# A change to a kernel

A Trainium2 kernel in Tile for eight cores. Each change is traced through the code before it is run; then its result is given, and at the end why.

## The inputs

From the reference program:

~~~python
D_MODEL = 2048
BATCH = 1
SEQ = 256
DEPTH = 1
ATT_WIDTH = D_MODEL // 2
ATT_HEAD_DIM = 64
ATT_HEADS = ATT_WIDTH // ATT_HEAD_DIM
ATT_KV_HEADS = 4
ATT_KV_WIDTH = ATT_KV_HEADS * ATT_HEAD_DIM
WINDOW = 128
ATT_BLOCK = 128
ML_WIDTH = D_MODEL // 2
ML_HEADS = 4
ML_HEAD_DIM = ML_WIDTH // ML_HEADS
ML_CHUNK = 64
CONV_WIDTH = 4
F_BIAS_LO = 3.0
F_BIAS_HI = 6.0
N_BRANCHES = 2
PEER_HEADS = 8
N_KEYS = 128
N_EXPERTS = N_KEYS * N_KEYS
PEER_KEY_DIM = 128
PEER_TOPK_HALF = 16
PEER_TOPK = 16
PEER_TOKEN_BLOCK = 128
EPS = 1e-6
NEG_INF = -1e30
IN_SIZES = (ATT_WIDTH, ATT_KV_WIDTH, ATT_KV_WIDTH,
            ML_WIDTH, ML_WIDTH, ML_WIDTH, ML_WIDTH, ML_HEADS, ML_HEADS,
            N_BRANCHES * D_MODEL)
IN_WIDTH = sum(IN_SIZES)
F_OFFSET = ATT_WIDTH + 2 * ATT_KV_WIDTH + 4 * ML_WIDTH + ML_HEADS
kernel_name = "hybrid_swa_mlstm_peer_block"
_drawn_inputs = setup_float32
def setup_float32(seed: int = 0) -> dict:
    key = jax.random.key(0)
    ks = jax.random.split(key, 20)
    f32 = jnp.float32
    def nrm(k, shape, scale):
        return jax.random.normal(k, shape, f32) * scale
    Dp = DEPTH
    b_in = nrm(ks[3], (Dp, IN_WIDTH), 0.02)
    b_in = b_in.at[:, F_OFFSET:F_OFFSET + ML_HEADS].add(jnp.linspace(F_BIAS_LO, F_BIAS_HI, ML_HEADS))
    return {
        "x": nrm(ks[0], (BATCH, SEQ, D_MODEL), 1.0),
        "norm_mix_g": 1.0 + nrm(ks[1], (Dp, D_MODEL), 0.02),
        "w_in": nrm(ks[2], (Dp, D_MODEL, IN_WIDTH), D_MODEL ** -0.5),
        "b_in": b_in,
        "conv_w": nrm(ks[4], (Dp, CONV_WIDTH, 2 * ML_WIDTH), CONV_WIDTH ** -0.5),
        "conv_b": nrm(ks[5], (Dp, 2 * ML_WIDTH), 0.02),
        "q_norm_g": 1.0 + nrm(ks[6], (Dp, ATT_HEAD_DIM), 0.02),
        "k_norm_g": 1.0 + nrm(ks[7], (Dp, ATT_HEAD_DIM), 0.02),
        "sinks": nrm(ks[8], (Dp, ATT_HEADS), 0.5),
        "ml_norm_g": 1.0 + nrm(ks[9], (Dp, ML_WIDTH), 0.02),
        "w_proj_att": nrm(ks[10], (Dp, ATT_WIDTH, D_MODEL), ATT_WIDTH ** -0.5),
        "w_proj_ml": nrm(ks[11], (Dp, ML_WIDTH, D_MODEL), ML_WIDTH ** -0.5),
        "w_out": nrm(ks[12], (Dp, D_MODEL, D_MODEL), D_MODEL ** -0.5),
        "norm_ffn_g": 1.0 + nrm(ks[13], (Dp, D_MODEL), 0.02),
        "w_peer_q": nrm(ks[14], (Dp, D_MODEL, PEER_HEADS * 2 * PEER_KEY_DIM), D_MODEL ** -0.5),
        "peer_keys": nrm(ks[15], (Dp, PEER_HEADS, 2, N_KEYS, PEER_KEY_DIM), PEER_KEY_DIM ** -0.5),
        "peer_u": nrm(ks[16], (Dp, N_EXPERTS, D_MODEL), D_MODEL ** -0.5),
        "peer_v": nrm(ks[17], (Dp, N_EXPERTS, D_MODEL), PEER_HEADS ** -0.5),
    }
def setup_float32(seed=0):
    import zlib
    import numpy as np
    out = dict(_drawn_inputs(seed))
    spreads = {}
    factors = {'norm_mix_g': 2.693,
     'conv_b': 36.402,
     'q_norm_g': 6.733,
     'k_norm_g': 6.597,
     'sinks': 143.628,
     'ml_norm_g': 15.082,
     'norm_ffn_g': 13.741}
    for name, (base, spread) in spreads.items():
        noise = np.random.default_rng([zlib.crc32(name.encode()), seed]).standard_normal(out[name].shape)
        drawn = base * np.exp(spread * noise) if base else spread * noise
        out[name] = __import__('jax').numpy.asarray(drawn.astype(out[name].dtype))
    for name, factor in factors.items():
        out[name] = (out[name] * factor).astype(out[name].dtype)
    return out
def setup_inputs():
    return {k: jnp.asarray(v).astype(jnp.bfloat16) for k, v in setup_float32(0).items()}
~~~

## The kernel

This version passes the check below. Parts that the changes do not touch are left out, as marked.

~~~python
import numpy as np
import concourse.bass as bass
import concourse.tile as tile
from concourse import mybir
from concourse.libnrt import get_dma_mask_from_physical
from concourse.replica_groups import get_cc_xor_peer_info
F32 = mybir.dt.float32
F16 = mybir.dt.float16
BF = mybir.dt.bfloat16
U32 = mybir.dt.uint32
A = mybir.AluOpType
ACT = mybir.ActivationFunctionType
AX = mybir.AxisListType
EIGHT = ("core_a", "core_b", "hbm")
GROUPS = [list(range(8))]
# ... lines 16 to 30 left out
def kernel(tc: tile.TileContext, ins: dict, outs: list) -> None:
    nc = tc.nc
    V, S, G, T, D = nc.vector, nc.scalar, nc.gpsimd, nc.tensor, nc.sync
    out = outs[0]
    x = ins["x"][0]
    w_in = ins["w_in"][0]
    b_in = ins["b_in"]
    pid = D.partition_id()
    head = pid // 2
    S_pid = S.partition_id()
    S_head = S_pid // 2
# ... lines 42 to 47 stand in the diff
        sel_np[c, c // 2] = 1.0
        sel_np[c, 4 + c // 2] = 1.0
        half_np[c, c % 2] = 1.0
    tab_d = nc.inline_tensor(np.concatenate([sel_np, half_np], axis=1), name="core_tab")
    ET = mybir.EngineType
    with (
        tc.sbuf_pool(name="keep", bufs=1) as kp,
        tc.psum_pool(name="pm", bufs=4) as pm,
        tc.psum_pool(name="pt", bufs=2) as pt,
        tc.psum_pool(name="pu", bufs=2) as pu,
    ):
        def sb(shape, dt, name, tag=None):
            return kp.tile(shape, dt, name=name, tag=tag or name)
        def bank(name):
            return pm.tile([128, 512], F32, name=name, tag="bank")
        identb = sb([128, 128], BF, "identb")
        V.memset(identb[:], 1.0)
        G.affine_select(out=identb[:], in_=identb[:], pattern=[[-1, 128]], compare_op=A.is_equal,
# ... lines 66 to 78 left out
        pcol = sb([128, 12], F32, "pcol")
        lcol = sb([128, 8], F32, "lcol")
# ... lines 81 to 85 left out
        def se(shape, dt, name, tag=None):
            return ep.tile(shape, dt, name=name, tag=tag or name)
        def after(inst, gate):
            if gate is not None:
                tc.add_manual_dep(inst.ins, gate.ins.name,
                                  mybir.DependencyInfo(mybir.DependencyClass.Sync, mybir.DependencyReason.DATA),
                                  reason="paced load")
        def wload(dst, c0, n, q=D, a=0, b=16):
            return q.dma_start(out=dst, in_=w_in[a * 128:b * 128, bass.ds(c0, n)].rearrange("(k p) c -> p k c", p=128))
        def u_load(e, gate=None):
            after(D.dma_start(out=uT[e][:].rearrange("p k f -> p (k f)"),
                              in_=ins["peer_u"][0, e * 128:(e + 1) * 128, :]), gate)
        def u_flip(e, act_only=False, halves=(0, 1)):
            for hf in halves:
                ps = (pu if hf == 0 else pm).tile([128, 8, 128], BF, name="ups", tag="up" if hf == 0 else "bank")
                for k in range(8):
                    g_ = T.transpose(ps[:, k, :], uT[e][:, hf * 8 + k, :], identb[:])
                if hf == 0 and not act_only:
                    V.tensor_copy(uT[e][:, 0:8, :], ps[:])
                else:
                    S.copy(uT[e][:, hf * 8:(hf + 1) * 8, :], ps[:])
            return g_
        ms = tc.manual_schedule(engines={ET.PE, ET.Activation, ET.SP, ET.DVE})
        ms.__enter__()
        ms_pool = tc.manual_schedule(engines={ET.Pool})
        ms_pool.__enter__()
        xTr = se([128, 16, 256], BF, "xTr", "x_e1")
        for a, b in ((0, 12), (12, 16)):
            D.dma_start_transpose(out=xTr[:, a:b, :], in_=x[:, a * 128:b * 128])
# ... lines 115 to 118 left out
        cw = ins["conv_w"][0]
        def rows(q, dst, src):
            q.dma_start(out=dst, in_=src.rearrange("(k p) -> k p", p=128))
        rows(S, grow[:], ins["norm_mix_g"][0])
        for m in range(2):
            S.dma_start(out=prow[m * 4:4 + m * 4, :], in_=cw[:, bass.ds(m * 128 + S_qk, 128)])
# ... lines 125 to 138 stand in the diff
        G.dma_start(out=tab[:], in_=tab_d[bass.ds(G_pid, 1), :].partition_broadcast(128))
        sel = tab[:, 0:8]
        hsel = tab[:, 8:10]
# ... lines 142 to 152 stand in the diff
        inv_d = se([128, 512], BF, "inv_d")
        V.memset(inv_d[:], 1.0 / 2048.0)
        epsc = se([128, 1], F32, "epsc")
        V.memset(epsc[:], EPS)
        warm = pu.tile([128, 512], F32, name="warm", tag="up")
        for _ in range(11):
            T.matmul(warm[:], lhsT=inv_d[:, 0:128], rhs=inv_d[:], start=True, stop=True)
        def columns(dst, src, n):
            pps = pt.tile([128, n], BF, name="pps", tag="tp")
            T.transpose(pps[:], src[:], identb[0:n, 0:n])
            V.tensor_copy(dst[:], pps[:])
        gcol = se([128, 16], F32, "gcol")
        pss = bank("pss")
        for a, b, e in ((0, 1, V), (1, 2, S), (2, 5, V), (5, 7, S), (7, 10, V), (10, 12, S), (12, 14, V), (14, 15, S), (15, 16, V)):
            if e is V:
                V.tensor_tensor(out=xsq[:, a:b, :], in0=xTr[:, a:b, :], in1=xTr[:, a:b, :], op=A.mult)
            else:
                S.activation(xsq[:, a:b, :], xTr[:, a:b, :], ACT.Square)
            for k in range(a, b):
                T.matmul(pss[:, 0:256], lhsT=inv_d[:, 0:128], rhs=xsq[:, k, :], start=k == 0, stop=k == 15)
                if k == 8:
                    gps_ = pt.tile([128, 16], BF, name="pps", tag="tp")
                    T.transpose(gps_[:], grow[:], identb[0:16, 0:16])
                    pps_ = pt.tile([128, 12], BF, name="pps", tag="tp")
                    T.transpose(pps_[:], prow[:], identb[0:12, 0:12])
        V.tensor_copy(gcol[:], gps_[:])
        V.tensor_copy(pcol[:], pps_[:])
        rbx = se([128, 256], F32, "rbx")
        S.activation(rbx[:], pss[:, 0:256], ACT.Abs_reciprocal_sqrt, bias=epsc[:])
        xT = se([128, 16, 256], F16, "xT")
        xr = se([128, 9, 256], F32, "xr", "w_e")
        nx = 0
        for k in range(16):
            if k % 2 == 1 or k == 8:
                (G if k in (3, 7, 11, 15) else V).tensor_tensor(out=xr[:, nx, :], in0=xTr[:, k, :], in1=rbx[:], op=A.mult)
                S.activation(xT[:, k, :], xr[:, nx, :], ACT.Copy, scale=gcol[:, k:k + 1])
                nx += 1
# ... lines 190 to 201 stand in the diff
        diag = se([128, 8, 128], F16, "diag")
        for i in range(8):
            (G if i < 4 else V).tensor_scalar(out=diag[:, i, :], in0=identb[:], scalar1=pcol[:, i:i + 1], scalar2=None, op0=A.mult)
        ones1 = se([128, 128], BF, "ones1")
        V.memset(ones1[:], 1.0)
        qkps = [bank("qkps") for m in range(2)]
        qk_mms = []
        for k in range(16):
# ... lines 210 to 217 stand in the diff
        identf = sb([128, 128], F32, "identf")
        for t_ in (identh, identf):
            G.memset(t_[:], 1.0)
            G.affine_select(out=t_[:], in_=t_[:], pattern=[[-1, 128]], compare_op=A.is_equal,
                            fill=0.0, base=0, channel_multiplier=1)
        trih = sb([128, 256], F16, "trih")
        G.memset(trih[:], 1.0)
        G.affine_select(out=trih[:, 0:128], in_=trih[:, 0:128], pattern=[[1, 128]], compare_op=A.is_ge,
                        fill=0.0, base=0, channel_multiplier=-1)
        ntrih = sb([128, 256], F16, "ntrih")
        V.tensor_scalar(out=ntrih[:], in0=trih[:], scalar1=-1.0, scalar2=None, op0=A.mult)
        ninf = sb([128, 1], F32, "ninf")
        G.memset(ninf[:], -3e38)
        mbig = sb([128, 256], F32, "mbig")
        G.memset(mbig[:], 0.0)
        G.affine_select(out=mbig[:, 0:128], in_=mbig[:, 0:128], pattern=[[1, 128]], compare_op=A.is_ge,
                        fill=1e30, base=0, channel_multiplier=-1)
        wg0 = se([128, 16, 256], BF, "wg0", "w_b")
# ... lines 236 to 242 stand in the diff
        rr3 = se([128, 2, 3], F32, "rr3")
        gqs = se([128, 64], F32, "gqs")
        gks = se([128, 64], F32, "gks")
        ift = se([128, 2, 8], F32, "ift")
        snk = se([128, 2], F32, "snk")
# ... lines 248 to 250 left out
        atps, atqs = {}, {}
        def att_mm2(t, a, b):
            if a > 0:
                atps[t] = bank("atps")
            else:
                atqs[t] = pu.tile([128, 512], F32, name="atqs", tag="up")
            ps = atps[t] if a > 0 else atqs[t]
# ... lines 258 to 267 stand in the diff
        def att_sq(t):
            S.activation(sq3[:, t, 0:128], atqs[t][:, 0:128], ACT.Square, scale=0.125)
        def att_rms(t):
            V.tensor_reduce(out=ss3[:, t, :], in_=sq3[:, t, :].rearrange("p (h d) -> p h d", d=64), axis=AX.X, op=A.add)
# ... lines 272 to 282 stand in the diff
        ifh = se([128, 2, 2], F16, "ifh")
        def split16(dst, src):
            V.tensor_copy(dst[:, 0, :], src)
            V.tensor_tensor(out=dst[:, 1, :], in0=src, in1=dst[:, 0, :], op=A.subtract)
        att_proj(0)
        pc = pu.tile([128, 512], F32, name="cvps", tag="up")
        for m in range(2):
# ... lines 290 to 298 stand in the diff
        S.activation(nf[:], nf[:], ACT.Ln, bias=1.0)
        split16(ifh, iff[:, :, 0])
        V.tensor_scalar(out=gqs[:], in0=gqk[:, 0, :], scalar1=0.125, scalar2=None, op0=A.mult)
# ... lines 302 to 317 stand in the diff
            h = arm.logical % 2
            me = arm.pa.phys
# ... lines 320 to 331 stand in the diff
        mattn = sb([128, 2, 256], BF, "mattn")
        G.memset(mattn[:], 0.0)
        for h in range(2):
            G.affine_select(out=mattn[:, h, 0:128], in_=mattn[:, h, 0:128], pattern=[[1, 128]],
                            compare_op=A.is_gt, fill=NEG, base=0, channel_multiplier=-1)
            G.affine_select(out=mattn[:, h, 128:256], in_=mattn[:, h, 128:256], pattern=[[-1, 128]],
                            compare_op=A.is_ge, fill=NEG, base=0, channel_multiplier=1)
        onesh = sb([128, 128], F16, "onesh")
        G.memset(onesh[:], 1.0)
        onesb = sb([128, 128], BF, "onesb")
        G.memset(onesb[:], 1.0)
        onesf = sb([128, 128], F32, "onesf")
        G.memset(onesf[:], 1.0)
        iota2 = sb([128, 128, 2], F16, "iota2")
        G.iota(iota2[:], pattern=[[1, 128], [0, 2]], base=0, channel_multiplier=0,
               allow_small_or_imprecise_dtypes=True)
        iota16 = sb([128, 16], F16, "iota16")
        G.iota(iota16[:], pattern=[[1, 16]], base=0, channel_multiplier=0,
               allow_small_or_imprecise_dtypes=True)
        phalf = sb([128, 8], F32, "phalf")
        G.memset(phalf[:], -0.5)
        ms_pool.__exit__(None, None, None)
        rows(D, lrow[0:1, :], b_in[0, bass.ds(4608 + pid * 128, 128)])
        rows(D, lrow[1:3, :], b_in[0, bass.ds(5640 + pid * 256, 256)])
# ... lines 356 to 385 stand in the diff
        atmp = se([128, 2, 128], F32, "atmp")
        for t in range(2):
            V.scalar_tensor_tensor(out=atmp[:, t, :], in0=pF[:, t * 128:128 + t * 128], scalar=1.0, in1=identf[:],
                                   op0=A.mult, op1=A.mult, accum_out=acol[:, t:t + 1])
        Dm = se([128, 384], F32, "Dm")
        V.scalar_tensor_tensor(out=Dm[:, 0:256], in0=cb[:], scalar=acol[:, 0:1], in1=mbig[:], op0=A.subtract, op1=A.max)
# ... lines 392 to 402 stand in the diff
        att_sq(0)
        S.activation(em[:], em[:], ACT.Exp, scale=-1.0)
        att_rms(0)
        Sc = se([128, 384], F16, "Sc")
        V.scalar_tensor_tensor(out=Sc[:], in0=pS[:, 0:384], scalar=1.0 / 16.0, in1=Dm[:], op0=A.mult, op1=A.mult)
        att_mm2(1, 0, 128)
        att_sq(1)
        att_qk(0)
# ... lines 411 to 418 stand in the diff
        S.activation(rr3[:, 1, :], rr3[:, 1, :], ACT.Exp, scale=-0.5)
        nsnk = se([128, 2], F32, "nsnk")
# ... lines 421 to 431 stand in the diff
        T.matmul(pD[:, 256:512], lhsT=onesb[:], rhs=sqn[:, 0:256], start=True, stop=False)
        T.matmul(pD[:, 256:512], lhsT=onesb[:], rhs=sqn[:, 256:512], start=False, stop=True)
        hn = se([128, 256], F32, "hn")
        hn2 = se([128, 256], F32, "hn2")
        dd = se([128, 256], F32, "dd")
        R = se([128, 256], F32, "R")
        so = se([128, 256], F32, "so")
# ... lines 439 to 441 left out
        for t in range(2):
            ps = pt.tile([128, 3, 128], F16, name="qkt", tag="tp")
            T.transpose(ps[:, 0, :], qd[:, t, :], identh[:])
            for h in range(2):
                T.transpose(ps[:, 1 + h, :], kd[:, t, h, :], identh[:])
# ... lines 447 to 467 stand in the diff
            nk = 128 if t == 0 else 256
            mo = 128 if t == 0 else 0
            ps = scp[t] = bank("sps")
            for h in range(2):
                o_ = ps[:, h * nk:(h + 1) * nk]
                T.matmul(o_, lhsT=identb[:], rhs=mattn[:, h, mo:256], start=True, stop=False)
                T.matmul(o_, lhsT=qT[:, t * 128:(t + 1) * 128],
                         rhs=kT[:, h, 0:nk], start=False, stop=True)
        def att_max(t):
# ... lines 477 to 482 left out
            V.tensor_tensor(out=es[:], in0=snk[:], in1=mx[:], op=A.add)
        def att_exp(t):
# ... lines 485 to 488 left out
            for h in range(2):
                S.activation(pe_[:, h, 0:nk], ps[:, h * nk:(h + 1) * nk], ACT.Exp, bias=mx[:, h:h + 1], accum_out=z[:, h:h + 1])
            S.activation(es[:], es[:], ACT.Exp)
        def att_norm(t):
            nk = 128 if t == 0 else 256
            z = zs[t]
            V.tensor_tensor(out=z[:], in0=z[:], in1=ess[t][:], op=A.add)
# ... lines 496 to 498 left out
        def att_out(t):
            nkt = 1 + t
            pT_ps = pt.tile([128, 4, 128], F16, name="pT_ps", tag="tp")
            pT = se([128, 4, 128], F16, f"pT{t}")
            for h in range(2):
                for j in range(nkt):
                    T.transpose(pT_ps[:, h * nkt + j, :], pn[t][:, h, j * 128:(j + 1) * 128], identh[:])
            V.tensor_copy(pT[:, 0:2 * nkt, :], pT_ps[:, 0:2 * nkt, :])
            return pT
        def att_av(t, pT):
# ... lines 509 to 523 stand in the diff
        att_exp(0)
        V.tensor_scalar(out=hn[:], in0=pN[:, 0:256], scalar1=hsel[:, 0:1], scalar2=None, op0=A.mult)
# ... lines 526 to 538 stand in the diff
        S.copy(send1[:, 0, :], pav[:, 0:256])
        V.scalar_tensor_tensor(out=send1[:, 1, :], in0=hn2[:], scalar=lcol[:, 5:6], in1=R[:], op0=A.mult, op1=A.mult)
        with nc.allow_low_precision(reason="a sum with one nonzero term"):
            V.tensor_reduce(out=fold[:], in_=identb[:].rearrange("p (r q) -> p q r", r=8), axis=AX.X, op=A.add)
        V.tensor_scalar(out=owner[:], in0=hsel, scalar1=tab[:, 3:4], scalar2=None, op0=A.mult)
        gbh = se([128, 4], F32, "gbh")
        V.tensor_scalar(out=gbh[:], in0=lcol[:, 1:5], scalar1=0.5, scalar2=None, op0=A.mult)
# ... lines 546 to 550 left out
        V.tensor_scalar(out=sd[:], in0=r1[:], scalar1=1.0, scalar2=None, op0=A.add)
        V.reciprocal(sd[:], sd[:])
        V.tensor_tensor(out=scol[:], in0=sd[:], in1=r1[:], op=A.mult)
        V.tensor_scalar(out=sbc[:], in0=rbx[:], scalar1=1.0, scalar2=None, op0=A.add)
        V.reciprocal(sbc[:], sbc[:])
        V.tensor_tensor(out=sbc[:], in0=sbc[:], in1=rbx[:], op=A.mult)
        e1 = se([128, 8, 2, 256], F16, "e1", "x_e1")
        with tc.collective(replica_groups=GROUPS, shared_outs=[e1[:]], sems=1) as cc:
# ... lines 559 to 565 stand in the diff
        def gate_tanh(j, src):
# ... lines 567 to 575 stand in the diff
        ns = [0, 0, 0]
        def merge(m):
            c_ = slice(m * 256, (m + 1) * 256)
            pA = bank("pA")
            pM = bank("pM")
            for k in range(8):
                T.matmul(pA[:, 0:256], lhsT=wpa[:, k, m * 128:(m + 1) * 128], rhs=e1[:, k, 0, :], start=k == 0, stop=k == 7)
            V.scalar_tensor_tensor(out=mg1[:, c_], in0=gt[:, m, :], scalar=1.0, in1=pA[:, 0:256], op0=A.add, op1=A.mult)
            for k in range(8):
                g_ = T.matmul(pM[:, 0:256], lhsT=wpm[:, k, m * 128:(m + 1) * 128], rhs=e1[:, k, 1, :], start=k == 0, stop=k == 7)
            V.scalar_tensor_tensor(out=mg2[:, c_], in0=gt[:, 2 + m, :], scalar=1.0, in1=pM[:, 0:256], op0=A.add, op1=A.mult)
            V.tensor_tensor(out=send2[:, m, :], in0=mg1[:, c_], in1=mg2[:, c_], op=A.add)
        e2 = se([128, 2, 8, 256], F16, "e2", "x_e2")
        with tc.collective(replica_groups=GROUPS, shared_outs=[e2[:]], sems=2) as cc:
            for m in range(2):
                merge(m)
                ns[m] = cc.remote_dma_broadcast_einops(e2[:, m], send2[:, m, :], remote_sem=cc.sems[m], repeat="R p f -> S p R f")
            sent = cc.last_trigger
            for m in range(2):
                cc.wait_inc(cc.sems[m], ns[m], acquire=[e2[:, m]])
        pxo = pt.tile([128, 4, 128], BF, name="pxo", tag="tp")
# ... lines 597 to 599 left out
        S.copy(xownT[:].rearrange("p m (t q) -> p (m t) q", t=2), pxo[:])
        u_flip(0)
        gate = u_flip(1)
        u_load(2, gate)
        u_load(3)
        keys = se([128, 2, 128], BF, "keys")
        D.dma_start(out=keys[:], in_=ins["peer_keys"][0, 0].rearrange("c n k -> n c k"))
        pO2 = [bank(f"pO2{m}") for m in range(2)]
# ... lines 608 to 615 left out
        for m in range(2):
            V.scalar_tensor_tensor(out=x2[:, m, :], in0=pO2[m][:, 0:256], scalar=0.5, in1=xownT[:, m, :], op0=A.mult, op1=A.add)
            V.scalar_tensor_tensor(out=send3[:, m * 256:(m + 1) * 256], in0=x2[:, m, :], scalar=lcol[:, 6 + m:7 + m], in1=sbc[:],
                                   op0=A.mult, op1=A.mult)
        for m in range(2):
            V.tensor_tensor(out=zt[:, m, :], in0=x2[:, m, :], in1=sbc[:], op=A.mult)
            S.activation(sqz[:, m, :], zt[:, m, :], ACT.Square)
        pq = bank("pq")
        u_flip(2)
        u_flip(3)
        pkT = pt.tile([128, 2, 128], BF, name="pkT", tag="tp")
        for c in range(2):
            T.transpose(pkT[:, c, :], keys[:, c, :], identb[:])
        S.copy(keysT[:], pkT[:])
        with tc.collective(replica_groups=GROUPS, shared_outs=[yall[:], ysum[:]], sems=3) as cc:
            for m in range(2):
                ns[m] = cc.remote_dma_broadcast_einops(yall[:, m], send3[:, m * 256:(m + 1) * 256], remote_sem=cc.sems[m],
# ... lines 633 to 639 left out
            ns[2] = cc.remote_dma_broadcast_einops(ysum[:], send3[:, 512:516], remote_sem=cc.sems[2], repeat="R p f -> S p R f")
            sent = cc.last_trigger
            for m in range(2):
                cc.wait_inc(cc.sems[m], ns[m], acquire=[yall[:, m]])
            cc.wait_inc(cc.sems[2], ns[2], acquire=[ysum[:]])
        D.dma_start_transpose(out=uA[:], in_=ins["peer_u"][0, 512:1152, :])
        D.dma_start_transpose(out=uB[:], in_=ins["peer_u"][0, 1152:2048, :])
# ... lines 647 to 652 left out
        def v_load(n, gate=None):
            q, b = n // 4, n % 4
            after(D.dma_start(out=vt[:, 4 * b:4 * b + 4, q * 512:(q + 1) * 512],
                              in_=ins["peer_v"][0, b * 512:(b + 1) * 512, q * 512:(q + 1) * 512].rearrange("(i p) f -> p i f", p=128)), gate)
# ... lines 657 to 660 left out
        V.tensor_reduce(out=ss4[:], in_=ysum[:].rearrange("p r t -> p t r"), axis=AX.X, op=A.add)
        V.tensor_tensor(out=ss2[:], in0=ss4[:, 0:2], in1=ss4[:, 2:4], op=A.add)
        V.scalar_tensor_tensor(out=se2[:], in0=scol[:], scalar=EPS, in1=scol[:], op0=A.mult, op1=A.mult)
        V.scalar_tensor_tensor(out=ss2[:], in0=ss2[:], scalar=1.0 / 8.0, in1=se2[:], op0=A.mult, op1=A.add)
        G.tensor_tensor(out=r2[:], in0=ss2[:], in1=phalf[:, 0:2], op=A.pow)
        r2h = sl([128, 2], F32, "r2h")
        V.tensor_scalar(out=r2h[:], in0=r2[:], scalar1=0.5, scalar2=None, op0=A.mult)
        rdg = sl([128, 2, 128], F16, "rdg")
        prb = bank("prb")
        for t in range(2):
            V.tensor_scalar(out=rdg[:, t, :], in0=identh[:], scalar1=r2[:, t:t + 1], scalar2=None, op0=A.mult)
        qpT = sl([128, 2, 256], F16, "qpT")
        gate = None
        pqp = [bank("pqp") for c in range(2)]
# ... lines 675 to 682 left out
        for c in range(2):
            S.copy(qpT[:, c, :], pqp[c][:, 0:256])
# ... lines 685 to 687 left out
        for m in range(2):
            for r in range(0, 8, 2):
                V.tensor_tensor(out=xs[:, m, r:r + 2, :], in0=yall[:, m, r:r + 2, :],
                                in1=rbc[:].unsqueeze(1).to_broadcast([128, 2, 256]), op=A.mult)
        def scores():
            psc = bank("psc")
# ... lines 694 to 697 left out
            for t in range(2):
                S.copy(sc[:, 2 * t:2 * t + 2, :].rearrange("p a n -> p (a n)"), psc[:, t * 256:(t + 1) * 256])
# ... lines 700 to 716 left out
        def topk():
# ... lines 718 to 723 left out
            for t in range(2):
                V.tensor_tensor(out=cand[:, t, :].rearrange("p (a b) -> p a b", b=16),
                                in0=tv[:, 2 * t, :].unsqueeze(2).to_broadcast([128, 16, 16]),
                                in1=tv[:, 2 * t + 1, :].unsqueeze(1).to_broadcast([128, 16, 16]), op=A.add)
# ... lines 728 to 734 left out
            for t in range(2):
                S.activation(ge[:, t, :], cv[:, t, :], ACT.Tanh, bias=nmx[:, t:t + 1], scale=r2h[:, t:t + 1])
# ... lines 737 to 746 left out
            V.tensor_scalar(out=gd[:], in0=ge[:], scalar1=-1.0, scalar2=1.0, op0=A.mult, op1=A.add)
            V.tensor_tensor(out=eq[:], in0=paf[:].rearrange("p t c k -> p (t c) k").unsqueeze(3).to_broadcast([128, 4, 16, 16]),
                            in1=iota16[:].unsqueeze(1).unsqueeze(1).to_broadcast([128, 4, 16, 16]), op=A.is_equal)
            V.reciprocal(gd[:], gd[:])
            V.tensor_tensor(out=eq[:], in0=eq[:], in1=tif[:].unsqueeze(2).to_broadcast([128, 4, 16, 16]), op=A.mult)
            for t in range(2):
                V.scalar_tensor_tensor(out=ge[:, t, :], in0=ge[:, t, :], scalar=1.0, in1=gd[:, t, :], op0=A.add, op1=A.mult,
                                       accum_out=zg[:, t:t + 1])
            with nc.allow_low_precision(reason="a sum with one nonzero integer below 128"):
                for t in range(2):
                    V.tensor_reduce(out=pk[:, t, 0:2, :], in_=eq[:, 2 * t:2 * t + 2], axis=AX.X, op=A.add)
# ... lines 758 to 766 left out
        def route():
            ppk = pt.tile([16, 3, 256], F16, name="ppk", tag="tp")
            for t in range(2):
                for c in range(3):
                    T.transpose(ppk[:, c, t * 128:(t + 1) * 128], pk[:, t, c, :], identh[:])
            send4 = sl([16, 8, 3, 32], F16, "send4")
            V.tensor_copy(send4[:].rearrange("p s c f -> p c s f"), ppk[:].rearrange("p c (s f) -> p c s f", f=32))
            with tc.collective(replica_groups=GROUPS, shared_outs=[ijg[:]], sems=1) as cc:
                n = cc.remote_dma_broadcast_einops(ijg[:].rearrange("p c f -> p (c f)"), send4[:].rearrange("p s c f -> p s (c f)"),
                                                   remote_sem=cc.sems[0], rearrange="R p S f -> S (R p) f")
                cc.wait_inc(cc.sems[0], n, acquire=[ijg[:]])
# ... lines 778 to 780 left out
        def col2(c, a, b):
            return ijg[:, c, 2 * a:2 * b].rearrange("p (a b) -> p a b", b=2).unsqueeze(2).to_broadcast([128, b - a, 128, 2])
        def hot(a, b):
            io = iota2[:].unsqueeze(1).to_broadcast([128, b - a, 128, 2])
# ... lines 785 to 787 left out
        def w_mm(q):
            pw = pu.tile([128, 4, 128], F32, name="pw", tag="up")
# ... lines 790 to 792 left out
            (V.tensor_copy if q == 7 else S.copy)(Ws[:, :, :, q * 4:q * 4 + 4].rearrange("p s i t -> p t (s i)"), pw[:])
        x2t = sl([128, 2, 256], F32, "x2t")
        x2r = []
        def x2_rows():
# ... lines 797 to 803 left out
            for t in range(2):
                dst = x2r[t][:].rearrange("p (r f) -> p r f", r=8)
                with tc.collective(replica_groups=GROUPS, shared_outs=[dst], sems=1) as cc:
                    n = cc.remote_dma_broadcast_einops(dst, x2t[:, t, :], remote_sem=cc.sems[0], rearrange="R (S p) f -> S p R f")
                    cc.wait_inc(cc.sems[0], n, acquire=[dst])
        def w_send():
            with tc.collective(replica_groups=GROUPS, shared_outs=[Wt[:]], sems=1) as cc:
                n = cc.remote_dma_broadcast_einops(Wt[:].rearrange("p s i t -> p s (i t)"), Ws[:].rearrange("p s i t -> p s (i t)"),
                                                   remote_sem=cc.sems[0], rearrange="R p S f -> S p R f")
                cc.wait_inc(cc.sems[0], n, acquire=[Wt[:]])
# ... lines 814 to 823 left out
        for i in range(16):
            ps = bank("aps")
            gate = None
            for k in range(16):
                g_ = T.matmul(ps[:, 0:256], lhsT=uT[i][:, 2 * (k % 8) + k // 8, :], rhs=xs[:, k // 8, k % 8, :],
                              start=k == 0, stop=k == 15)
                gate = gate or g_
# ... lines 831 to 862 left out
        def scatter(cc, j, t, a, b):
            return cc.remote_dma_broadcast_einops(oR[t][:, a:b], oT[t][:, a:b], remote_sem=cc.sems[j],
                                                  rearrange="R (S p) f -> S (R p) f")
        def gather(cc, j, t, a, b):
            return cc.remote_dma_broadcast_einops(fall[t][:, a:b], fin[t][:, a:b], remote_sem=cc.sems[j],
# ... lines 868 to 885 left out
        with tc.collective(replica_groups=GROUPS, shared_outs=[oR[0][:]], sems=1) as cc:
            n = scatter(cc, 0, 0, 0, 2048)
            cc.wait_inc(cc.sems[0], n, acquire=[oR[0][:]])
        down(1, 0, {10: chunk(0, 0), 14: chunk(0, 1)})
        down(1, 1, {2: chunk(0, 2), 6: chunk(0, 3)})
        with tc.collective(replica_groups=GROUPS, shared_outs=[fall[0], oR[1][:, 0:1024]], sems=2) as cc:
            n = gather(cc, 0, 0, 0, 2048)
            n2 = scatter(cc, 1, 1, 0, 1024)
            cc.wait_inc(cc.sems[0], n, acquire=[fall[0]])
            store(0, 0, 2048)
            cc.wait_inc(cc.sems[1], n2, acquire=[oR[1][:, 0:1024]])
# ... lines 897 to 912 left out
        def gather_block(cc, j):
            c, n = BLOCKS[j]
            return cc.remote_dma_broadcast_einops(part[j][:], oT[1][:, c:c + n], remote_sem=cc.sems[j + 2], repeat="R p f -> S p R f")
# ... lines 916 to 923 left out
        with tc.collective(replica_groups=GROUPS, shared_outs=[fall[1][:], oR[1][:, 1024:1664], part[0][:], part[1][:]], sems=5) as cc:
# ... lines 925 to 928 left out
            cc.wait_inc(cc.sems[0], nA, acquire=[fall[1][:, 0:1024]])
            store(1, 0, 1024)
            cc.wait_inc(cc.sems[1], nB, acquire=[oR[1][:, 1024:1664]])
# ... lines 932 to 935 left out
            cc.wait_inc(cc.sems[2], n0, acquire=[part[0][:]])
            sum_block(0)
            cc.wait_inc(cc.sems[3], n1, acquire=[part[1][:]])
            sum_block(1)
            cc.wait_inc(cc.sems[4], nC, acquire=[fall[1][:, 1024:1664]])
# ... lines 941 to 943 left out
~~~

## The check

Each version is built for the chip and then run in the instruction-level simulator with its race detector on. The run must end, and the outputs must be finite and agree with the reference within bounds. A version can fail by a data race, a semaphore race, a deadlock, NaN or inf, wrong values, a read of memory that it has not written, or a refusal by the build. The simulator fills memory that was never written with NaN and refuses most reads of bytes that still belong to an earlier tile. Tile gives a tile its slot at its first write; tiles of one tag take their slots in the order in which the code first writes them, while other ready work may be reordered; a deadlock over slots is found when the kernel is built. The race detector takes semaphore waits and drains, with what follows from them, as order. Queue order serves between TensorE's matmuls and transposes, except in the row-tile case below; on another engine it does not order a compute instruction's write after an earlier compute instruction's read, whatever the distance. It also counts as data races, when nothing orders them, two engines on one PSUM bank and 32-partition quadrant, reads included; two matmuls from different row tiles of one tiling mode into one bank and quadrant; and two Pool instructions in which different Q7 cores both read or both write the same 16 partitions, the cores being counted from each operand's start partition. A wait on an engine's compute instruction covers its earlier compute instructions. Most reads of SBUF or PSUM bytes last written under another tensor's name are refused, padding included.

## Change 1, to the kernel above

~~~diff
--- before.py
+++ after.py
@@ -42,6 +42,7 @@
     G_pid = G.partition_id()
     G_head = G_pid // 2
     D_qk, S_qk, G_qk = (p % 2 * 1024 + p // 2 * 256 for p in (pid, S_pid, G_pid))
+    D_kv, G_kv = (p % 2 * 256 + p // 2 * 64 for p in (pid, G_pid))
     sel_np = np.zeros((8, 8), np.float32)
     half_np = np.zeros((8, 2), np.float32)
     for c in range(8):
@@ -125,14 +126,12 @@
         rows(S, prow[10:12, :], b_in[0, bass.ds(1536 + S_qk, 256)])
         wqk = se([128, 16, 256], BF, "wqk", "w_a")
         wload(wqk[:, 0:8, :], 1536 + S_qk, 256, S, 0, 8)
-        wat = se([128, 16, 264], BF, "wat", "w_d")
+        wat = se([128, 16, 256], BF, "wat", "w_d")
         wload(wqk[:, 8:16, :], 1536 + D_qk, 256, D, 8, 16)
-        wmv = se([128, 16, 128], BF, "wmv")
-        wo = se([128, 16, 128], BF, "wo")
-        wload(wat[:, :, 256:264], 5632, 8)
-        wload(wat[:, :, 128:192], 1024 + head * 64, 64)
-        wload(wat[:, :, 192:256], 1280 + head * 64, 64)
-        brow = se([128, 392], BF, "brow")
+        wx = se([128, 16, 256], BF, "wx")
+        wload(wat[:, :, 192:200], 5632, 8)
+        wload(wat[:, :, 128:192], 1024 + D_kv, 64)
+        brow = se([128, 456], BF, "brow")
         V.memset(brow[:], 0.0)
         rows(G, prow[8:10, :], ins["conv_b"][0, bass.ds(G_qk, 256)])
         tab = se([128, 10], F32, "tab")
@@ -142,11 +141,10 @@
         gqk = se([128, 2, 64], BF, "gqk")
         G.dma_start(out=gqk[:, 0, :], in_=ins["q_norm_g"][0:1, :].partition_broadcast(128))
         G.dma_start(out=gqk[:, 1, :], in_=ins["k_norm_g"][0:1, :].partition_broadcast(128))
-        G.dma_start(out=brow[0:1, 256:264], in_=b_in[0:1, 5632:5640])
+        G.dma_start(out=brow[0:1, 192:200], in_=b_in[0:1, 5632:5640])
         G.dma_start(out=brow[0:1, 0:128], in_=b_in[0:1, bass.ds(G_pid * 128, 128)])
-        G.dma_start(out=brow[0:1, 128:256].rearrange("o (j c) -> o j c", j=2),
-                    in_=b_in[0:1, 1024:1536].rearrange("o (j c) -> o j c", j=2)[:, :, bass.ds(G_head * 64, 64)])
-        G.dma_start(out=brow[0:1, 264:392], in_=b_in[0:1, bass.ds(3584 + G_pid * 128, 128)])
+        G.dma_start(out=brow[0:1, 128:192], in_=b_in[0:1, bass.ds(1024 + G_kv, 64)])
+        G.dma_start(out=brow[0:1, 200:456], in_=b_in[0:1, bass.ds(3584 + G_qk, 256)])
         snk_b = se([128, 2], BF, "snk_b")
         G.dma_start(out=snk_b[:], in_=ins["sinks"][0:1, :].partition_broadcast(128))
         xsq = se([128, 16, 256], BF, "xsq", "x_e2")
@@ -190,12 +188,12 @@
             else:
                 V.scalar_tensor_tensor(out=xT[:, k, :], in0=xTr[:, k, :], scalar=gcol[:, k:k + 1], in1=rbx[:], op0=A.mult, op1=A.mult)
         S.preload_act_table_set("silu_and_others")
-        mqk = se([128, 512], F16, "mqk")
-        mv = se([128, 256], F16, "mv")
-        bqk = se([128, 2, 512], F16, "bqk")
-        bv = se([128, 2, 256], F16, "bv")
+        mqk = se([128, 640], F16, "mqk")
+        mx_ = se([128, 512], F16, "mx_")
+        bqk = se([128, 2, 640], F16, "bqk")
+        bx = se([128, 2, 512], F16, "bx")
         pad = se([128, 2], F16, "pad")
-        pair = tc.collective(replica_groups=GROUPS, shared_outs=[bqk[:], bv[:], pad[:]], sems=3)
+        pair = tc.collective(replica_groups=GROUPS, shared_outs=[bqk[:], bx[:], pad[:]], sems=3)
         pcc = pair.__enter__()
         xpre = se([128, 2, 260], F16, "xpre", "t2_2")
         V.memset(xpre[:, :, 0:3], 0.0)
@@ -210,8 +208,9 @@
             for m in range(2):
                 qk_mms.append(T.matmul(qkps[m][:, 0:256], lhsT=wqk[:, k, m * 128:(m + 1) * 128], rhs=xT[:, k, :],
                                        start=k == 0, stop=k == 15))
-        after(wload(wmv[:], 3584 + pid * 128, 128), qk_mms[0])
+        after(wload(wx[:], 3584 + D_qk, 256), qk_mms[0])
         after(wload(wat[:, 0:8, 0:128], pid * 128, 128, D, 0, 8), qk_mms[20])
+        after(wload(wat[:, 8:16, 0:128], pid * 128, 128, D, 8, 16), qk_mms[31])
         for m in range(2):
             S.activation(xpre[:, m, 3:259], qkps[m][:, 0:256], ACT.Identity, bias=pcol[:, 10 + m:11 + m])
         identh = sb([128, 128], F16, "identh")
@@ -236,7 +235,6 @@
         wg1 = se([128, 16, 256], BF, "wg1", "w_e")
         qd = se([128, 2, 128], F16, "qd")
         kd = se([128, 2, 2, 128], F16, "kd")
-        va = se([128, 2, 64], F16, "va")
         iff = se([128, 2, 2], F32, "iff")
         sq3 = se([128, 2, 192], F32, "sq3")
         ss3 = se([128, 2, 3], F32, "ss3")
@@ -258,10 +256,12 @@
             for k in range(16):
                 T.matmul(ps[:, a:b], lhsT=xT[:, k, t * 128:(t + 1) * 128], rhs=wat[:, k, a:b], start=k == 0, stop=False)
             T.matmul(ps[:, a:b], lhsT=ones1[:], rhs=brow[:, a:b], start=False, stop=True)
+        kv_copies = []
         def att_proj(t):
-            att_mm2(t, 128, 264)
+            att_mm2(t, 128, 200)
             ps = atps[t]
-            V.tensor_tensor(out=ift[:, t, :], in0=ps[:, 256:264], in1=sel, op=A.mult)
+            kv_copies.append(V.tensor_copy(mqk[:, 512 + t * 64:576 + t * 64], ps[:, 128:192]))
+            V.tensor_tensor(out=ift[:, t, :], in0=ps[:, 192:200], in1=sel, op=A.mult)
             V.tensor_reduce(out=iff[:, t, :], in_=ift[:, t, :].rearrange("p (a b) -> p a b", b=4), axis=AX.X, op=A.add)
             V.scalar_tensor_tensor(out=nf[:, t:t + 1], in0=iff[:, t, 1:2], scalar=-1.0, in1=iff[:, t, 1:2], op0=A.mult, op1=A.min)
             V.tensor_scalar(out=mf[:, t:t + 1], in0=iff[:, t, 1:2], scalar1=0.0, scalar2=None, op0=A.min)
@@ -272,11 +272,10 @@
             S.activation(rr3[:, t, :], ss3[:, t, :], ACT.Ln, bias=epsc[:])
             S.activation(rr3[:, t, :], rr3[:, t, :], ACT.Exp, scale=-0.5)
         def att_qk(t):
-            ps = atps[t]
             for h in range(2):
                 V.scalar_tensor_tensor(out=qd[:, t, h * 64:(h + 1) * 64], in0=atqs[t][:, h * 64:(h + 1) * 64],
                                        scalar=rr3[:, t, h:h + 1], in1=gqs[:], op0=A.mult, op1=A.mult)
-            V.scalar_tensor_tensor(out=kd[:, t, 0, 0:64], in0=ps[:, 128:192], scalar=rr3[:, t, 2:3], in1=gks[:],
+            V.scalar_tensor_tensor(out=kd[:, t, 0, 0:64], in0=bqk[:, 0, 512 + t * 64:576 + t * 64], scalar=rr3[:, t, 2:3], in1=gks[:],
                                    op0=A.mult, op1=A.mult)
             V.tensor_copy(kd[:, t, 1, 64:128], kd[:, t, 0, 0:64])
         lfh = se([128, 2, 2], F16, "lfh")
@@ -290,9 +289,7 @@
             for i in range(4):
                 T.matmul(pc[:, m * 256:(m + 1) * 256], lhsT=diag[:, m * 4 + i, :], rhs=xpre[:, m, i:i + 256], start=i == 0, stop=i == 3)
         for m in range(2):
-            gate = S.activation(mqk[:, m * 256:(m + 1) * 256], pc[:, m * 256:(m + 1) * 256], ACT.Silu, bias=pcol[:, 8 + m:9 + m])
-        after(wload(wat[:, 8:16, 0:128], pid * 128, 128, D, 8, 16), gate)
-        wload(wo[:], 4608 + pid * 128, 128)
+            S.activation(mqk[:, m * 256:(m + 1) * 256], pc[:, m * 256:(m + 1) * 256], ACT.Silu, bias=pcol[:, 8 + m:9 + m])
         S.preload_act_table_set("natural_log_exp_and_others")
         att_proj(1)
         S.activation(nf[:], nf[:], ACT.Exp)
@@ -302,16 +299,36 @@
         V.tensor_copy(gks[:], gqk[:, 1, :])
         V.tensor_tensor(out=lf[:], in0=mf[:], in1=nf[:], op=A.subtract)
         split16(lfh, lf[:])
+        pF = bank("pF")
+        def over(col):
+            return col.to_broadcast([128, 128])
+        def decay_sum(ps, tri, last):
+            for p in range(2):
+                T.matmul(ps, lhsT=over(lfh[:, p, 0:1]), rhs=tri[:], start=p == 0, stop=False)
+                T.matmul(ps[:, 128:256], lhsT=over(lfh[:, p, 1:2]), rhs=tri[:, 0:128], start=False, stop=last and p == 1)
+        def decay():
+            decay_sum(pF[:, 0:256], ntrih, False)
+            for p in range(2):
+                for t in range(2):
+                    T.matmul(pF[:, t * 128:(t + 1) * 128], lhsT=over(ifh[:, p, t:t + 1]), rhs=identh[:], start=False, stop=p == 1 and t == 1)
+            decay_sum(pF[:, 256:512], trih, True)
+        pS = bank("pS")
+        def qk_scores():
+            for j in range(0, 512, 256):
+                T.matmul(pS[:, 0:256], lhsT=bqk[:, 1, j:j + 128], rhs=bqk[:, 0, j:j + 256], start=j == 0, stop=j == 256)
+            for j in range(0, 512, 256):
+                T.matmul(pS[:, 256:384], lhsT=bqk[:, 1, j + 128:j + 256], rhs=bqk[:, 0, j + 128:j + 256], start=j == 0, stop=j == 256)
         for t in range(2):
-            S.copy(va[:, t, :], atps[t][:, 192:256])
-            S.activation(sq3[:, t, 128:192], atps[t][:, 128:192], ACT.Square, scale=0.125)
-        mvps = pu.tile([128, 512], F32, name="mvps", tag="up")
+            ps = pu.tile([128, 512], F32, name="xps", tag="up")
+            for k in range(16):
+                T.matmul(ps[:, 0:256], lhsT=xT[:, k, t * 128:(t + 1) * 128], rhs=wx[:, k, :], start=k == 0, stop=False)
+                if t == 1 and k == 6:
+                    decay()
+                    qk_scores()
+            T.matmul(ps[:, 0:256], lhsT=ones1[:], rhs=brow[:, 200:456], start=False, stop=True)
+            gate = S.copy(mx_[:, t * 256:(t + 1) * 256], ps[:, 0:256])
         for t in range(2):
-            o_ = mvps[:, t * 128:(t + 1) * 128]
-            for k in range(16):
-                T.matmul(o_, lhsT=xT[:, k, t * 128:(t + 1) * 128], rhs=wmv[:, k, :], start=k == 0, stop=False)
-            T.matmul(o_, lhsT=ones1[:], rhs=brow[:, 264:392], start=False, stop=True)
-        gate = S.copy(mv[:], mvps[:, 0:256])
+            S.activation(sq3[:, t, 128:192], bqk[:, 0, 512 + t * 64:576 + t * 64], ACT.Square, scale=0.125)
         got = 0
         passed = pcc.remote_sem_update_broadcast(pcc.sems[2]).ins.remote_sem_inc()
         for arm in tc.SwitchCoreId([ET.Pool]):
@@ -320,12 +337,12 @@
             peer = get_cc_xor_peer_info(arm.logical, 1, node_id_4=arm.node_id_4)
             to = ((peer.peer_pid, peer.peer_routing_id, peer.peer_dma_mask),
                   (arm.pa.pnc, arm.pa.rid, get_dma_mask_from_physical(me, me)))
-            for dst, src, sem in ((bqk, mqk, 0), (bv, mv, 1)):
+            for dst, src, sem in ((bqk, mqk, 0), (bx, mx_, 1)):
                 for p, r, mask in to:
                     pcc.remote_dma(dst[:, h, :], src[:], remote_sem=pcc.sems[sem], pid=p, routing_id=r, dma_engine_mask=mask)
             got = sum(mask.bit_count() for p, r, mask in to)
         pcc.wait_inc(pcc.sems[0], got, acquire=[bqk[:]])
-        pcc.wait_inc(pcc.sems[1], got, acquire=[bv[:]])
+        pcc.wait_inc(pcc.sems[1], got, acquire=[bx[:]])
         pcc.wait_inc(pcc.sems[2], passed, acquire=[pad[:]])
         pair.__exit__(None, None, None)
         G.memset(kd[:], 0.0)
@@ -356,30 +373,28 @@
         rows(D, lrow[3:5, :], b_in[0, bass.ds(7688 + pid * 256, 256)])
         rows(D, lrow[5:6, :], ins["ml_norm_g"][0])
         rows(D, lrow[6:8, :], ins["norm_ffn_g"][0])
-        after(wload(wg0[:], 5640 + pid * 256, 256), gate)
+        after(wload(wg0[:], 5640 + pid * 256, 256), kv_copies[1])
         wpam = se([128, 16, 256], BF, "wpam", "w_a")
         wpa = wpam[:, 0:8, :]
         wpm = wpam[:, 8:16, :]
         wou = se([128, 16, 256], BF, "wou", "w_d")
-        wload(wg1[:], 7688 + pid * 256, 256)
+        wload(wg1[:, 0:8, :], 7688 + pid * 256, 256, D, 0, 8)
+        after(wload(wg1[:, 8:16, :], 7688 + pid * 256, 256, D, 8, 16), gate)
         D.dma_start(out=wpa, in_=ins["w_proj_att"][0].rearrange("(k p) c -> p k c", p=128))
         D.dma_start(out=wpm, in_=ins["w_proj_ml"][0].rearrange("(k p) c -> p k c", p=128))
         xown = se([128, 2, 256], BF, "xown")
         D.dma_start(out=xown[:], in_=x[:, bass.ds(pid * 256, 256)].rearrange("(t p) c -> p t c", p=128))
         u_load(0)
         D.dma_start(out=wou[:], in_=ins["w_out"][0].rearrange("(k p) c -> p k c", p=128))
-        pF = bank("pF")
-        def over(col):
-            return col.to_broadcast([128, 128])
-        def decay_sum(ps, tri, last):
-            for p in range(2):
-                T.matmul(ps, lhsT=over(lfh[:, p, 0:1]), rhs=tri[:], start=p == 0, stop=False)
-                T.matmul(ps[:, 128:256], lhsT=over(lfh[:, p, 1:2]), rhs=tri[:, 0:128], start=False, stop=last and p == 1)
-        decay_sum(pF[:, 0:256], ntrih, False)
-        for p in range(2):
-            for t in range(2):
-                T.matmul(pF[:, t * 128:(t + 1) * 128], lhsT=over(ifh[:, p, t:t + 1]), rhs=identh[:], start=False, stop=p == 1 and t == 1)
-        decay_sum(pF[:, 256:512], trih, True)
+        gt = se([128, 4, 256], F16, "gt")
+        gps = {}
+        def gate_mm(j, a=0, b=16):
+            w = wg0 if j < 2 else wg1
+            if a == 0:
+                gps[j] = bank("gps") if j == 2 else pu.tile([128, 512], F32, name="gps", tag="up")
+            for k in range(a, b):
+                g_ = T.matmul(gps[j][:, 0:256], lhsT=w[:, k, (j % 2) * 128:(j % 2 + 1) * 128], rhs=xT[:, k, :], start=k == 0, stop=k == 15)
+            return g_
         cb = se([128, 256], F32, "cb")
         V.tensor_tensor_scan(out=cb[:], data0=pF[:, 0:256], data1=ninf[:].to_broadcast([128, 256]), initial=-3e38, op0=A.max, op1=A.max)
         acol = se([128, 2], F32, "acol")
@@ -392,11 +407,6 @@
         V.scalar_tensor_tensor(out=Dm[:, 256:384], in0=cb[:, 128:256], scalar=acol[:, 1:2], in1=mbig[:, 0:128],
                                op0=A.subtract, op1=A.max)
         S.activation(Dm[:], Dm[:], ACT.Exp, scale=-1.0)
-        pS = bank("pS")
-        for j in range(0, 512, 256):
-            T.matmul(pS[:, 0:256], lhsT=bqk[:, 1, j:j + 128], rhs=bqk[:, 0, j:j + 256], start=j == 0, stop=j == 256)
-        for j in range(0, 512, 256):
-            T.matmul(pS[:, 256:384], lhsT=bqk[:, 1, j + 128:j + 256], rhs=bqk[:, 0, j + 128:j + 256], start=j == 0, stop=j == 256)
         em = se([128, 256], F32, "em")
         V.tensor_tensor(out=em[:], in0=pF[:, 256:512], in1=cb[:], op=A.add)
         att_mm2(0, 0, 128)
@@ -411,8 +421,8 @@
         V.tensor_reduce(out=ss3[:, 1, :], in_=sq3[:, 1, :].rearrange("p (h d) -> p h d", d=64), axis=AX.X, op=A.add)
         pN = bank("pN")
         for h in range(2):
-            T.matmul(pN[:, h * 256:(h + 1) * 256], lhsT=bv[:, h, 0:128], rhs=Sc[:, 0:256], start=True, stop=False)
-            T.matmul(pN[:, h * 256 + 128:(h + 1) * 256], lhsT=bv[:, h, 128:256], rhs=Sc[:, 256:384], start=False, stop=True)
+            T.matmul(pN[:, h * 256:(h + 1) * 256], lhsT=bx[:, 0, h * 128:(h + 1) * 128], rhs=Sc[:, 0:256], start=True, stop=False)
+            T.matmul(pN[:, h * 256 + 128:(h + 1) * 256], lhsT=bx[:, 0, 256 + h * 128:384 + h * 128], rhs=Sc[:, 256:384], start=False, stop=True)
         sqn = se([128, 512], BF, "sqn")
         S.activation(rr3[:, 1, :], ss3[:, 1, :], ACT.Ln, bias=epsc[:])
         S.activation(sqn[:], pN[:], ACT.Square)
@@ -421,11 +431,9 @@
         V.tensor_copy(snk[:], snk_b[:])
         V.tensor_scalar(out=nsnk[:], in0=snk_b[:], scalar1=-1.0, scalar2=None, op0=A.mult)
         att_qk(1)
-        pO = pu.tile([128, 512], F32, name="pO", tag="up")
-        def o_mm(a, b):
-            for k in range(a, b):
-                T.matmul(pO[:, 0:256], lhsT=wo[:, k, :], rhs=xT[:, k, :], start=k == 0, stop=k == 15)
-        o_mm(0, 8)
+        ot = se([128, 2, 128], F16, "ot")
+        oh = bx[:, 1, :].rearrange("p (t h c) -> p t h c", t=2, h=2)
+        gate_mm(0, 0, 8)
         pD = bank("pD")
         T.matmul(pD[:, 0:256], lhsT=onesh[:], rhs=Sc[:, 0:256], start=True, stop=False)
         T.matmul(pD[:, 128:256], lhsT=onesh[:], rhs=Sc[:, 256:384], start=False, stop=True)
@@ -447,21 +455,17 @@
             V.tensor_copy(qT[:, t * 128:(t + 1) * 128], ps[:, 0, :])
             V.tensor_copy(kT[:, :, t * 128:(t + 1) * 128], ps[:, 1:3, :])
         columns(lcol, lrow, 8)
-        o_mm(8, 16)
+        V.tensor_scalar(out=ot[:], in0=oh[:, :, 0, :], scalar1=hsel[:, 0:1], scalar2=None, op0=A.mult)
+        V.scalar_tensor_tensor(out=ot[:], in0=oh[:, :, 1, :], scalar=hsel[:, 1:2], in1=ot[:], op0=A.mult, op1=A.add)
+        gate_mm(0, 8, 16)
+        pot = pt.tile([128, 256], F16, name="pot", tag="tp")
+        for t in range(2):
+            T.transpose(pot[:, t * 128:(t + 1) * 128], ot[:, t, :], identh[:])
         V.tensor_tensor(out=dd[:], in0=dd[:], in1=em[:], op=A.max)
         V.scalar_tensor_tensor(out=dd[:], in0=dd[:], scalar=EPS, in1=dd[:], op0=A.mult, op1=A.mult)
         V.scalar_tensor_tensor(out=R[:], in0=pD[:, 256:512], scalar=1.0 / 256.0, in1=dd[:], op0=A.mult, op1=A.add)
         V.tensor_scalar(out=R[:], in0=R[:], scalar1=1e-18, scalar2=1e18, op0=A.max, op1=A.min)
         S.activation(R[:], R[:], ACT.Ln)
-        gt = se([128, 4, 256], F16, "gt")
-        gps = {}
-        def gate_mm(j, a=0, b=16):
-            w = wg0 if j < 2 else wg1
-            if a == 0:
-                gps[j] = bank("gps") if j == 2 else pu.tile([128, 512], F32, name="gps", tag="up")
-            for k in range(a, b):
-                g_ = T.matmul(gps[j][:, 0:256], lhsT=w[:, k, (j % 2) * 128:(j % 2 + 1) * 128], rhs=xT[:, k, :], start=k == 0, stop=k == 15)
-            return g_
         pn = [se([128, 2, 256], F16, f"pn{t}") for t in range(2)]
         scp, mxs, ess, pes, zs = {}, {}, {}, {}, {}
         def att_mm(t):
@@ -509,15 +513,15 @@
             nkt = 1 + t
             for h in range(2):
                 for j in range(nkt):
-                    T.matmul(pav[h * 64:(h + 1) * 64, t * 128:(t + 1) * 128], lhsT=va[:, j, :], rhs=pT[:, h * nkt + j, :],
+                    T.matmul(pav[h * 64:(h + 1) * 64, t * 128:(t + 1) * 128], lhsT=bqk[:, 1, 512 + j * 64:576 + j * 64], rhs=pT[:, h * nkt + j, :],
                              start=j == 0, stop=j == nkt - 1)
         att_mm(1)
         att_max(1)
         att_mm(0)
-        V.tensor_scalar(out=so[:], in0=pO[:, 0:256], scalar1=lcol[:, 0:1], scalar2=-40.0, op0=A.add, op1=A.max)
+        V.tensor_scalar(out=so[:], in0=pot[:], scalar1=-40.0, scalar2=None, op0=A.max)
         att_max(0)
         send1 = se([128, 2, 256], F16, "send1")
-        gate_mm(0)
+        gate_mm(1)
         att_exp(1)
         S.activation(so[:], so[:], ACT.Exp, scale=-1.0)
         S.activation(so[:], so[:], ACT.Ln, bias=1.0)
@@ -526,13 +530,13 @@
         att_norm(1)
         V.scalar_tensor_tensor(out=hn2[:], in0=pN[:, 256:512], scalar=hsel[:, 1:2], in1=hn[:], op0=A.mult, op1=A.add)
         att_norm(0)
-        gate_mm(1, 0, 3)
+        gate_mm(2, 0, 6)
         pT1 = att_out(1)
-        gate_mm(1, 3, 5)
+        gate_mm(2, 6, 10)
         pT0 = att_out(0)
         V.scalar_tensor_tensor(out=R[:], in0=R[:], scalar=0.5, in1=so[:], op0=A.mult, op1=A.add)
         S.activation(R[:], R[:], ACT.Exp, scale=-1.0)
-        gate_mm(1, 5, 8)
+        gate_mm(2, 10, 12)
         pav = bank("pav")
         att_av(1, pT1)
         att_av(0, pT0)
@@ -559,7 +563,7 @@
             n = cc.remote_dma_broadcast_einops(e1[:], send1[:], remote_sem=cc.sems[0], repeat="R p a f -> S p R a f")
             cc.wait_inc(cc.sems[0], n, acquire=[e1[:]])
             sent = cc.last_trigger
-        gate = gate_mm(1, 8, 16)
+        gate = gate_mm(2, 12, 16)
         after(D.dma_start(out=wq_p[:], in_=ins["w_peer_q"][0].rearrange("(k p) c -> p k c", p=128)), gate)
         u_load(1)
         S.preload_act_table_set("gelu_and_others")
@@ -567,9 +571,9 @@
             S.activation(gt[:, j, :], src, ACT.Tanh, bias=gbh[:, j:j + 1], scale=0.5)
         gate_tanh(0, gps[0][:, 0:256])
         gate_tanh(1, gps[1][:, 0:256])
-        for j in range(2, 4):
-            gate_mm(j)
-            gate_tanh(j, gps[j][:, 0:256])
+        gate_tanh(2, gps[2][:, 0:256])
+        gate_mm(3)
+        gate_tanh(3, gps[3][:, 0:256])
         mg1 = se([128, 512], F32, "mg1", "t2_0")
         mg2 = se([128, 512], F32, "mg2", "t2_1")
         send2 = se([128, 2, 256], F16, "send2")
~~~

### Trace

1. The diff, hunk by hunk.
 - `D_kv, G_kv`: a new column offset per core.
 - Loads: `wat` goes from 264 to 256 columns (tag w_d), `wx` replaces `wmv` and `wo`, `brow` goes from 392 to 456.
 - `brow` DMAs: kv bias at 128:192, gates at 192:200, the x bias at 200:456.
 - Pair buffers: `mqk` 640, `mx_` 512, `bqk` [2,640], `bx` [2,512]; `shared_outs` is renamed to match.
 - Paced loads: `wx` and the upper half of `wat`. `va` is removed.
 - `att_proj`: columns 128:200, with a copy into `mqk[:, 512:640]`. `att_qk` reads K from `bqk`.
 - The late `wat` load and the `wo` load are removed.
 - `pF`, `pS`, `decay` and `qk_scores` are moved up into the new xps loop, and the `sq3` squares read `bqk`.
 - The sends and the second wait use `bx`. Gates for wg0 and wg1 change.
 - `pN` reads `bx`, `pO` is replaced by `ot` and `pot`, and `pav` reads V from `bqk`.
 - Gate matmuls are regrouped.

2. Offsets. For core 5, `p % 2` is 1 and `p // 2` is 2, so D_kv = 256 + 128 = 384 and 1024 + 384 = 1408, which is V (1280) head 2. Core 4 gives 1024 + 128 = 1152, which is K head 2. D_qk for core 5 is 1024 + 512 = 1536, so 3584 + 1536 = 5120 is the o block (4608) of head 2; core 4 gives 4096, v of head 2. Slot 0 therefore holds q, K and v, and slot 1 holds k, V and o. The indices are consistent.

3. `brow` and `wat`. `att_mm2(t, 128, 200)` reads `wat[:, k, 128:200]`, whose writers are the loads of 128:192 and 192:200. Columns 200:256 have no writer and no reader. `brow[:, 200:456]` is 256 wide; rows 1 to 127 are zero from the memset and row 0 comes from the DMAs. Adding the row through `ones1` gives the o bias too, so dropping `lcol[:, 0:1]` from `so` is right.

4. `mqk` columns. For t = 0 the copy fills 512:576, for t = 1 it fills 576:640, and Silu fills 0:512. All 640 columns are written locally before the send, which comes later in the code.

5. `bx` layout. `mx_[:, t*256:(t+1)*256]` gives position t*256 + h*128 + c. The `pN` operands h*128 and 256 + h*128 match it, and `oh` with `(t h c)` matches too. `ot` keeps the half chosen by `hsel`. `pot` is F16 from F16 `ot` and `identh`, 512 bytes per partition, within a bank; two unit-step transposes land in separate columns. The VectorE reader `so` has one PSUM input. This place is sound.

6. Who writes `bqk` before each read? In code order the writers are
`pcc.remote_dma(dst[:, h, :], src[:], remote_sem=pcc.sems[sem], ...)`
and the point that acquires the result is
`pcc.wait_inc(pcc.sems[0], got, acquire=[bqk[:]])`.
No printed memset or copy touches `bqk`; the earlier `pair.__enter__()` only names it in `shared_outs`.

7. Who reads it, and where? In the xps loop, t = 0 runs k = 0..15 with no extra call. At t = 1, after the matmul for k = 6, `decay()` and then `qk_scores()` run. The first matmul in `qk_scores` has `lhsT=bqk[:, 1, 0:128], rhs=bqk[:, 0, 0:256]`, the second uses j = 256, and two more read 128:256 and 384:512. The loop is followed by
`S.activation(sq3[:, t, 128:192], bqk[:, 0, 512 + t * 64:576 + t * 64], ACT.Square, scale=0.125)`.
All of this stands above `got = 0`, hence above every `remote_dma` and above `wait_inc`.

8. Could something still make these reads wait for arrival? Dependencies are recorded as instructions are traced, from the access history of a tile. When the four matmuls are traced, the history of `bqk` contains no arriving data, so there is no read-after-write edge on semaphore 0. The PE and Activation orders are fixed by `manual_schedule`, so the reads keep their places on those engines, and it adds no wait for the sends. The inputs of `decay` are ready (`lfh`, `ifh`, `ntrih`, `trih`, `identh`), so nothing there stands in for the missing wait.

9. Could the data happen to arrive first? The printed lines give no wait for that. On Pool the send of `bqk` follows `passed`, and the later acquire is a write after these readers, which orders the opposite direction. A remote write from the peer landing during the matmuls would also be unordered against them, a race on the same bytes. The Trainium skill's DMA page says that only the full completion semaphore shows that data has landed; no such wait precedes the PE reads.

10. If the reads did depend on the acquire, would it end? `wait_inc` on sems[0] follows, on Pool, the `bx` send, which needs `mx_` for t = 1, which needs the PE matmuls behind `qk_scores`. That would be a cycle. The trace order records no such edge, so this remains a lesser alternative.

11. What do the reads return? `bqk` has its own tag, so its bytes hold no finished data; never-written SBUF is NaN in the simulator, or earlier bytes under another name, which are refused. The first affected access is `T.matmul(pS[:, 0:256], ...)`; the Square follows it.

12. Remaining places. `att_qk` and `pav` read `bqk` after the acquire and are ordered. The last `gate_mm(2, 12, 16)` continues an accumulation in the bank `gps[2]`; its start is k = 0 alone and no other group is printed in that bank. `wou` on w_d follows the last `wat` read through slot release. `wg0` waits on the second kv copy. No fault shows there.

13. Weighing. The certain fault is the read of the exchanged `bqk` ahead of the exchange, present on every core and every schedule. The forecast is a read of memory not yet written; a race with the incoming remote write, or a cycle if the builder ties these reads to the acquire, ranks below it.

Verdict before the run: it reads memory that it has not written, or goes out of bounds (chance of passing: 4 in 100).

### Result

The version read memory that it had not written, or went out of bounds.

~~~text
concourse.bass_interp.WorkerFailure: Worker process crashed during simulation: 1 (exit code 1), 2 (exit code 1), 3 (exit code 1), 4 (exit code 1), 5 (exit code 1), 6 (exit code 1), 7 (exit code 1), 8 (exit code 1)
Worker 1 raised RuntimeError: Attempt to read data for sbuf tensor bqk_255 (id: 46) accessed memory that's uninitialized
(The other workers' errors are in this exception's `raised`, and on stderr.)
~~~

## Trying a fix

Steps 6 to 8 found it: `bqk_255` in the message is the tile `bqk`, uninitialized when `qk_scores()` or the `sq3` Square reads it above the sends. Both readers must be traced after `pcc.wait_inc(pcc.sems[0], got, acquire=[bqk[:]])`; `decay()` reads no exchanged data and stays.

~~~diff
--- before.py
+++ after.py
@@ -325,9 +325,6 @@
                 if t == 1 and k == 6:
                     decay()
-                    qk_scores()
             T.matmul(ps[:, 0:256], lhsT=ones1[:], rhs=brow[:, 200:456], start=False, stop=True)
             gate = S.copy(mx_[:, t * 256:(t + 1) * 256], ps[:, 0:256])
-        for t in range(2):
-            S.activation(sq3[:, t, 128:192], bqk[:, 0, 512 + t * 64:576 + t * 64], ACT.Square, scale=0.125)
         got = 0
         passed = pcc.remote_sem_update_broadcast(pcc.sems[2]).ins.remote_sem_inc()
@@ -346,4 +343,7 @@
         pcc.wait_inc(pcc.sems[2], passed, acquire=[pad[:]])
         pair.__exit__(None, None, None)
+        qk_scores()
+        for t in range(2):
+            S.activation(sq3[:, t, 128:192], bqk[:, 0, 512 + t * 64:576 + t * 64], ACT.Square, scale=0.125)
         G.memset(kd[:], 0.0)
         mattn = sb([128, 2, 256], BF, "mattn")
~~~

Every printed reader of `bqk` now follows its acquire and waits for the count. The sends need only `mqk` and `mx_`, whose producers precede the moved reads on TensorE and ScalarE, so no cycle arises. `pF` still takes its bank before `pS`. The wider exchange tiles and the later regrouped gate matmuls could hide a space or slot fault, but the printed order of slots is consistent, so a pass is likelier. Chance of passing: 83 in 100.

The patched version passed the check.

The pass confirms that tracing `qk_scores()` and the Squares below the acquire removes the uninitialized read; the patched version was not run on a chip. This cures the fault, as the readers now wait for the count. It gives up issuing the scores inside the xps loop. Placing the `bqk` sends and acquire before that loop, with the `bx` sends kept after it, is another place. No hunk was tested alone.

## Why change 1 failed

By default `wait_inc` executes nothing: of the accesses to the acquired buffer, only those that come later in the code wait for its count. Before the change the `pS` matmuls stood below `pair.__exit__(None, None, None)`, and the Square read the local `atps`.

A chip (not run) would be harmed too: the matmuls would take whatever SBUF held, since the Trainium skill's DMA page makes only the full completion count proof that data has landed.

The trace in hindsight. The forecast was right, for the right cause. Steps 6 to 8 decided it.

Step 10's "`wait_inc` on sems[0] follows, on Pool, the `bx` send" is the order of the code, not a Pool wait. By default it executes nothing; the `bqk` sends precede the `bx` sends inside the arm. The `bqk` sends need `mqk`, not `mx_`. The step itself set the cycle aside.

Step 9's "race" was not what the run met; the result does not settle whether it would also be reported.

The column offsets of steps 2 and 5 recount correctly. Step 12's clean finding agrees with the patched version, which keeps those lines and passes.

To carry over. When reads that need the data of an exchange are moved earlier, or an earlier read is pointed at the exchanged buffer, check that the `wait_inc` that acquires that buffer still stands above them in the code, because the acquire holds only later accesses.
